# A change to a kernel

A Trainium2 kernel in raw Bass. Each change is traced through the code before it is run; then its result is given, and at the end why.

## The inputs

From the reference program:

~~~python
D_MODEL = 1024
BATCH = 1
SEQ = 512
DEPTH = 2
DEC_BATCH = 1
DEC_SEQ = 32
PAST_LEN = 128
CHUNK = 64
N_EVEN = (DEPTH + 1) // 2
N_ODD = DEPTH // 2
ALPHA = (2 * DEPTH) ** 0.25
BETA = (8 * DEPTH) ** -0.25
LN_EPS = 1e-5
D_MIX = D_MODEL
GLA_HEADS = 4
GLA_DV = D_MIX // 2 // GLA_HEADS
GLA_DK = GLA_DV // 2
GLA_GATE_RANK = 16
GLA_GATE_TAU = 16.0
POOL_GROUPS = 4
POOL_WIDTH = D_MIX // 2
POOL_CH = POOL_WIDTH // POOL_GROUPS
POOL_WINDOWS = (2, 4, 8, 16)
POOL_HIST = 15
D_IN_EVEN = 2 * GLA_HEADS * GLA_DK + 2 * GLA_HEADS * GLA_DV + GLA_GATE_RANK + POOL_WIDTH
MLA_HEADS = 8
MLA_NOPE = 64
MLA_ROPE = 32
MLA_V = 64
MLA_Q_RANK = 256
MLA_KV_RANK = 128
ROPE_THETA = 10000.0
ATTN_Q_BLOCK = 128
MLA_SCALE = (MLA_NOPE + MLA_ROPE) ** -0.5
GMLP_GROUPS = 4
GMLP_WIDTH = D_MIX - MLA_HEADS * MLA_V
GMLP_CH = GMLP_WIDTH // GMLP_GROUPS
GMLP_CHUNK = 128
D_IN_ODD = MLA_Q_RANK + MLA_KV_RANK + MLA_ROPE + 2 * GMLP_WIDTH
N_GROUPS = 4
EXPERTS_PER_GROUP = 8
TOP_K = 2
~~~

The reference program's inputs, by name, type and shape:

~~~text
x_prompt: float32 [1, 512, 1024]
x_sample: float32 [1, 32, 1024]
state_gla: float32 [1, 1, 4, 64, 128]
state_pool: float32 [1, 1, 15, 512]
cache_mla_ckv: float32 [1, 1, 128, 128]
cache_mla_kpe: float32 [1, 1, 128, 32]
w_in_even: float32 [1, 1024, 2064]
w_gate_up: float32 [1, 16, 256]
b_gate: float32 [1, 256]
gla_norm_g: float32 [1, 128]
pool_w: float32 [1, 4, 128, 128]
pool_scale: float32 [1, 512]
w_out_even: float32 [1, 1024, 1024]
w_in_odd: float32 [1, 1024, 1440]
mla_q_norm_g: float32 [1, 256]
mla_w_uq: float32 [1, 256, 768]
mla_kv_norm_g: float32 [1, 128]
mla_w_uk: float32 [1, 128, 512]
mla_w_uv: float32 [1, 128, 512]
gmlp_norm_g: float32 [1, 512]
gmlp_norm_b: float32 [1, 512]
gmlp_ws: float32 [1, 4, 128, 128]
gmlp_bs: float32 [1, 4, 128]
w_out_odd: float32 [1, 1024, 1024]
ln_mix_g: float32 [2, 1024]
ln_mix_b: float32 [2, 1024]
router_group_w: float32 [2, 1024, 4]
router_group_b: float32 [2, 4]
router_expert_w: float32 [2, 1024, 32]
router_expert_b: float32 [2, 32]
expert_w1: float32 [2, 32, 1024, 256]
expert_w3: float32 [2, 32, 1024, 256]
expert_w2: float32 [2, 32, 256, 1024]
ln_ffn_g: float32 [2, 1024]
ln_ffn_b: float32 [2, 1024]
~~~

## The kernel

This version passes the check below. Parts that the changes do not touch are left out, as marked.

~~~python
import concourse.bass as bass
from concourse import mybir
from contextlib import ExitStack
import numpy as np
F32 = mybir.dt.float32
I32 = mybir.dt.int32
U32 = mybir.dt.uint32
ALU = mybir.AluOpType
ACT = mybir.ActivationFunctionType
AX = mybir.AxisListType
P = 128
DM = 1024
KT = DM // P
SEQ, DEC, PAST = 512, 32, 128
TOK = SEQ + DEC
ROWS = [128, 128, 128, 128, 32]
NT = len(ROWS)
# ... lines 18 to 20 left out
NE, DE = 32, 256
NG, EPG = 4, 8
SLOTS = 64
OVER = 2 * TOK // SLOTS + 1
MAXB = NE + OVER
# ... lines 26 to 31 stand in the diff
AW, MW = QR + P + MR, 512
SCALE = float((MN + MR) ** -0.5)
GH, GK, GV, GR = 4, 64, 128, 16
def put(table, name, array):
    a = np.zeros((P, array.shape[1]), np.float32)
    a[:array.shape[0]] = array
    table[name] = a
def constant_table():
    c = {}
    i = np.arange(P)
    put(c, "ident", np.eye(P))
    put(c, "tri_strict", (i[:, None] < i[None, :]) * 1.0)
# ... lines 44 to 54 stand in the diff
    chunk = i // 64
    put(c, "gate_sum", ((i[:, None] <= i[None, :]) & (chunk[:, None] == chunk[None, :])) / 16.0)
# ... lines 57 to 61 left out
        before = (i[:, None] - P) > (i[None, :] - w)
# ... lines 63 to 66 left out
    pos = np.concatenate([np.arange(SEQ), PAST + np.arange(DEC)])
    pos = np.concatenate([pos, np.zeros(NT * P - TOK)]).astype(np.float32)
    ang = (pos[:, None] * inv[None, :]).astype(np.float32).reshape(NT, P, 16).transpose(1, 0, 2)
# ... lines 70 to 76 stand in the diff
    at, places = 0, {}
    for g in ("all", "route", "even", "rope"):
        first = at
# ... lines 80 to 84 left out
class Constants:
    def __init__(self, nc, ctx, S, group, name):
        first, width = S.places["group " + group]
        self.places, self.tile = S.places, ctx.enter_context(nc.sbuf_tensor(name, [P, width], F32))
        self.source = S.d["constants"][:, first:first + width]
# ... lines 90 to 92 left out
class Stage(ExitStack):
    def __init__(self, nc, prefix):
        super().__init__()
        self.nc, self.prefix, self.sems = nc, prefix, []
    def sb(self, name, shape, dt=F32):
        return self.enter_context(self.nc.sbuf_tensor(self.prefix + name, shape, dt))
    def sem(self, name):
        self.sems.append(self.nc.alloc_semaphore(self.prefix + "s_" + name))
        return self.sems[-1]
# ... lines 102 to 107 left out
class Chain:
    def __init__(self, sem):
        self.sem, self.n = sem, 0
    def inc(self, ins):
        ins.then_inc(self.sem, 1)
        self.n += 1
        return self.n
class Norm:
    def __init__(self, nc, sb, sem, name, ring=2, by_act=False):
        self.nc, self.ring = nc, ring
        self.by_act = by_act
        if by_act:
            self.neg, self.shift = sb(name + "_neg", [P, ring]), sb(name + "_shift", [P, ring])
            self.shifted, self.gained = sem(name + "_shifted"), sem(name + "_gained")
        self.g, self.b = sb(name + "_g", [P, DM]), sb(name + "_b", [P, DM])
        self.st, self.mv = sb(name + "_st", [P, ring, 12]), sb(name + "_mv", [P, ring, 2])
        self.ve, self.rstd = (sb(name + s, [P, ring]) for s in ("_ve", "_rstd"))
        self.var, self.root, self.centred, self.scaled, self.done = (sem(name + s) for s in ("_var", "_root", "_centred", "_scaled", "_done"))
        self.chain = Chain(sem(name + "_dve"))
    def link(self, dve, ins):
        dve.wait_ge(self.chain.sem, self.chain.inc(ins))
# ... lines 129 to 137 left out
        V, i = self.nc.vector, t % self.ring
# ... lines 139 to 147 left out
        V, i = self.nc.vector, t % self.ring
        V.scalar_tensor_tensor(src[0:n, :], src[0:n, :], self.mv[0:n, i, 0:1], self.g[0:n, :], ALU.subtract, ALU.mult).then_inc(self.centred, 1)
    def finish(self, dve, t, n, src, dst):
        V, i = self.nc.vector, t % self.ring
# ... lines 152 to 154 left out
    def scalar(self, act, t, n, src=None):
        A, i = self.nc.scalar, t % self.ring
# ... lines 157 to 177 left out
class Weights(Stage):
    W13, W2 = KT * 2 * DE, 2 * DM
    def __init__(self, nc, S, layer):
        super().__init__(nc, f"w{layer}_")
        self.S, self.layer, self.more = S, layer, None
        self.in13 = [self.sem(f"in13_{j}") for j in range(NBUF)]
        self.in2 = [self.sem(f"in2_{j}") for j in range(NBUF)]
    def place(self, m):
        return m % NBUF
    def turn(self, m):
        return m // NBUF + 1
# ... lines 189 to 195 left out
    def load13(self, sp, e, j):
        for i, name in enumerate(("expert_w1", "expert_w3")):
            sp.dma_start(self.w13(j)[:, i, :, :, :], self.S.d[name][self.layer, bass.ds(e, 1), :, :].rearrange("e (h p k) n -> p (e h) k n", h=2, k=4)).then_inc(self.in13[j], 16)
    def load2(self, sp, e, j):
        sp.dma_start(self.w2(j), self.S.d["expert_w2"][self.layer, bass.ds(e, 1), :, :].rearrange("e (p f) n -> p (e f) n", f=2)).then_inc(self.in2[j], 16)
    def load_first(self, sp, places):
# ... lines 202 to 207 stand in the diff
        for h, bank in enumerate((lower, upper)):
            for k in rows:
# ... lines 210 to 220 left out
        ins = V.scalar_tensor_tensor(s[0:n, cols], x_tok[0:n, t, cols], ALPHA, y, ALU.mult, ALU.add)
# ... lines 222 to 226 left out
    for _ in range(3):
# ... lines 228 to 231 left out
    def __init__(self, nc, sb, sem, name, ring):
        self.nc, self.ring = nc, ring
        self.g, self.b = sb(name + "_g", [P, DM]), sb(name + "_b", [P, DM])
        self.st, self.mv, self.rstd = sb(name + "_st", [P, ring, 12]), sb(name + "_mv", [P, ring, 2]), sb(name + "_rstd", [P, ring])
        self.half, self.tmp = sb(name + "_half", [P, ring]), sb(name + "_tmp", [P, ring])
        self.done = sem(name + "_done")
        self.chain = Chain(sem(name + "_dve"))
    def link(self, dve, ins):
        dve.wait_ge(self.chain.sem, self.chain.inc(ins))
    def statistics(self, dve, i, n, src):
        V, r = self.nc.vector, i % self.ring
# ... lines 243 to 248 left out
        V, r = self.nc.vector, i % self.ring
# ... lines 250 to 254 left out
        for h, bank in enumerate((lower, upper)):
# ... lines 256 to 262 left out
def even_mixer(nc, S, W):
    bank, x_tok, ident = S.bank, S.x_tok, S.ident("ident")
# ... lines 265 to 268 left out
    ORDER = [0, 4, 1, 2, 3]
    PLACE = [ORDER.index(t) for t in range(NT)]
# ... lines 271 to 276 stand in the diff
        w = [S.shared[:, c * KT * 512:(c + 1) * KT * 512].rearrange("p (k n) -> p k n", k=KT) for c in range(4)]
        wg = sb("wg", [P, KT, GR])
        wo = sb("wo", [P, KT, DM])
        xT = sb("xT", [P, KT, TOK])
# ... lines 281 to 303 left out
        rs, rh, rq = sb("rs", [P, GH]), sb("rh", [P, GH]), sb("rq", [P, GH])
# ... lines 305 to 308 left out
        ln = RowNorm(nc, sb, sem, "mix", 2)
# ... lines 310 to 312 left out
        w_in = [sem(f"w_in{c}") for c in range(4)]
        wo_in = sem("wo_in")
        p_xT, a_xT, p_g, a_g = sem("p_xT"), sem("a_xT"), sem("p_g"), sem("a_g")
        p_in, in_sb = sem("p_in"), sem("in_sb")
        p_z, a_gate, d_la, p_b, d_d, a_exp, d_q, p_s, d_s = (sem(x) for x in ("p_z", "a_gate", "d_la", "p_b", "d_d", "a_exp", "d_q", "p_s", "d_s"))
        p_k2, a_k2, p_mix, a_mix, p_pool, a_pool = (sem(x) for x in ("p_k2", "a_k2", "p_mix", "a_mix", "p_pool", "a_pool"))
        p_sps, p_oc, d_st, a_sq, a_er, d_o, p_c, a_c = (sem(x) for x in ("p_sps", "p_oc", "d_st", "a_sq", "a_er", "d_o", "p_c", "a_c"))
        p_y, d_y, d_zero, d_gn = sem("p_y"), sem("d_y"), sem("d_zero"), sem("d_gn")
        dch, ach = Chain(sem("d_chain")), Chain(sem("a_chain"))
        block = ctx.enter_context(nc.Block(no_gpsimd_drain=True))
        D = S.d
        @block.sync
        def _(sp):
            sp.dma_start(S.ident.tile[:], S.ident.source).then_inc(c_in, 16)
            sp.dma_start(x_tok[:, 0:2, :], D["x_prompt"][0, 0:256, :].rearrange("(t p) d -> p t d", p=P)).then_inc(x_in[0], 16)
            sp.dma_start(x_tok[:, 2:4, :], D["x_prompt"][0, 256:512, :].rearrange("(t p) d -> p t d", p=P)).then_inc(x_in[1], 16)
            sp.dma_start(x_tok[0:DEC, 4, :], D["x_sample"][0]).then_inc(x_in[2], 16)
            win = D["w_in_even"][0].rearrange("(k p) n -> p k n", p=P)
            sp.dma_start(wg[:], win[:, :, GCOL:GCOL + GR]).then_inc(g_in, 16)
            for c in range(4):
# ... lines 333 to 338 stand in the diff
                src = state_s if j == 1 else state
                for h in range(2):
                    sp.dma_start(dst[0, 0].rearrange("(m h) k v -> h k m v", h=2)[h], src[64 * h:64 * h + 64, :, h, :]).then_inc(S.out_done, 16)
            for j, t in enumerate(ORDER):
                sp.wait_ge(ln.done, j + 1)
# ... lines 344 to 347 left out
        def _(act):
# ... lines 349 to 399 left out
            for j, t in enumerate(ORDER):
# ... lines 401 to 433 left out
                ins.then_inc(a_sq, 1)
                if ahead:
# ... lines 436 to 441 stand in the diff
            def link(ins):
                dve.wait_ge(dch.sem, dch.inc(ins))
# ... lines 444 to 519 left out
        def _(pool):
            for j, dst in ((1, S.o["pool_state_sample"]), (4, S.o["pool_state_prompt"])):
                n = ROWS[ORDER[j]]
                pool.wait_ge(in_sb, 4 * j + 4)
                pool.dma_start(dst[0, 0], xp[n - 15:n, j % 4, :]).then_inc(S.out_pool, 16)
            pool.wait_ge(S.out_pool, 32)
        @block.tensor
        def _(pe):
# ... lines 528 to 611 left out
            for j, t in enumerate(ORDER):
# ... lines 613 to 676 left out
                pe.wait_ge(d_o, j + 1)
                pe.wait_ge(a_pool, j + 1)
                for m in range(4):
# ... lines 680 to 685 stand in the diff
    FIRST, FW = [0, AW, AW + MW], [AW, MW, MW]
    KPOS = [0, 128, 256, 384, SEQ + PAST]
    with Stage(nc, "m1_") as ctx:
        sb = ctx.sb
        qT = sb("qT", [P, MH, TOK])
        kT = sb("kT", [P, MH, KEYS])
        val = sb("val", [P, NT + 1, MH * MV])
# ... lines 693 to 740 left out
            dch, ach, gch = Chain(sem("d_chain")), Chain(sem("a_chain")), Chain(sem("g_chain"))
# ... lines 742 to 837 left out
                def link(ins):
                    dve.wait_ge(dch.sem, dch.inc(ins))
# ... lines 840 to 1001 left out
        with Stage(nc, "m1a_") as ac:
# ... lines 1003 to 1011 left out
            free = S.shared[:, 2 * (W.W13 + W.W2):]
            catP = free[:, 0:KT * P].rearrange("p (k n) -> p k n", k=KT)
            ln = RowNorm(nc, ab, sem, "mix", 2)
            wo_in, ln_in = sem("wo_in"), sem("ln_in")
# ... lines 1016 to 1021 stand in the diff
            N_ITEMS = len(items)
            block = ac.enter_context(nc.Block(no_gpsimd_drain=True))
            @block.sync
            def _(sp):
# ... lines 1026 to 1031 stand in the diff
                    sp.dma_start(S.x_rows.rearrange("(t h) c -> t (h c)", h=2)[t * P:t * P + n, :], x_tok[0:n, t, :]).then_inc(S.x_stored, 16)
            @block.tensor
            def _(pe):
# ... lines 1035 to 1041 left out
                def turn(i):
                    t, h = items[i]
                    n = ROWS[t]
                    pe.wait_ge(a_p, i + 1)
                    if i >= 2:
                        pe.wait_ge(d_pT, i - 1)
                    for b, (_, at, rows) in enumerate(KB[t]):
                        mm = T.transpose(bank[3 + i % 2][0:rows, b * P:b * P + n], pr[0:n, i % 3, b * P:b * P + rows], ident[0:n, 0:n])
                    mm.then_inc(p_pT, 1)
# ... lines 1051 to 1112 left out
                pe.wait_ge(a_u, NT)
                sample_products(range(4, 8))
# ... lines 1115 to 1120 stand in the diff
                def turned_u(t, source):
                    n = ROWS[t]
# ... lines 1123 to 1132 left out
                for i, (t, h) in enumerate(items):
# ... lines 1134 to 1140 left out
                        turned_u(t - 1, 6)
                    if t >= 1 and h == 3:
# ... lines 1143 to 1148 stand in the diff
                def link(ins):
                    dve.wait_ge(dch.sem, dch.inc(ins))
# ... lines 1151 to 1211 left out
            def _(pool):
                pool.wait_ge(ln.done, NT)
def moe(nc, S, W):
    bank, x_tok, ident, gates = S.bank, S.x_tok, S.ident("ident"), S.gates
    layer, place, turn = W.layer, W.place, W.turn
    LAST = [place(PEELED), place(PEELED + 1)]
    L = f"l{layer}_"
    with Stage(nc, L) as ctx:
        sb = ctx.sb
        W.more = sb("more", [P, (NBUF - 2) * (W.W13 + W.W2)])
# ... lines 1222 to 1234 stand in the diff
            gi = rb("r_gi", [P, NT, 8], U32)
            gsel = rb("r_gsel", [P, NT])
            pen = rb("r_pen", [P, NT, NG])
            em = rb("r_em", [P, NT, NE])
# ... lines 1239 to 1243 left out
            dv = rb("r_dv", [P, NT])
            ed = rb("r_ed", [P, NT])
# ... lines 1246 to 1263 stand in the diff
            nblk = rb("r_nblk", [NE, 1])
            nblkb = rb("r_nblkb", [NE, P])
            bend = rb("r_bend", [NE, 1])
            cmpb = rb("r_cmpb", [NE, OVER])
            base = rb("r_base", [P, NE])
# ... lines 1269 to 1423 stand in the diff
                link(V.tensor_scalar(tmp1[:, 0:OVER // 2], C("pairs")[0:1, :], nb1[:], None, ALU.is_lt))
                link(V.reduce_sum(nb1[:], tmp1[:, 0:OVER // 2], AX.X))
                V.tensor_scalar(meta[:, MAXB:MAXB + 1], nb1[:], 2.0, float(NE - 4), ALU.mult, ALU.add)
# ... lines 1427 to 1445 stand in the diff
            sil = eb("e_sil", [SLOTS, 2, DE])
# ... lines 1447 to 1459 stand in the diff
                for m in range(NBUF, PEELED + 2):
                    j = place(m)
# ... lines 1462 to 1472 left out
                        W.load2(sp, e, LAST[j])
            @block.gpsimd
# ... lines 1475 to 1483 stand in the diff
                    pool.wait_ge(xT_ps, m + 1)
                    nc.gpsimd.tensor_copy(gcur[:, j:j + 1], gidx[:, bass.ds(m, 1)]).then_inc(g_cp, 1)
                    pool.wait_ge(g_cp, m + 1)
                    pool.sem_inc(going, 1)
# ... lines 1488 to 1645 left out
def combine(nc, S, layer, turned=None):
    bank, x_tok, ident, gates = S.bank, S.x_tok, S.ident("ident"), S.gates
    with Stage(nc, f"c{layer}_") as cc:
        cb, cs = cc.sb, cc.sem
        yin = cb("y", [P, 3, 2, DM])
        s = cb("s", [P, NT, DM])
        ln = Norm(nc, cb, cs, "ffn", ring=NT, by_act=True)
        y_in = [cs(f"y_in{j}") for j in range(3)]
        ln_w, summed, first, p_xT, a_xT = cs("ln_w"), cs("summed"), cs("first"), cs("p_xT"), cs("a_xT")
        block = cc.enter_context(nc.Block(no_gpsimd_drain=True))
# ... lines 1656 to 1674 left out
            def turn(t):
                n = ROWS[t]
                for h in range(2):
                    act.wait_ge(p_xT, 2 * t + h + 1)
                    A.activation(turned[0][:, 4 * h:4 * h + 4, t * P:t * P + n],
                                 bank[(2 * t + h) % 4][:].rearrange("p (k n) -> p k n", k=4)[:, :, 0:n], ACT.Copy).then_inc(a_xT, 1)
# ... lines 1681 to 1689 left out
        def _(dve):
            V = nc.vector
            for t, n in enumerate(ROWS):
                src = s[0:n, t, :]
# ... lines 1694 to 1700 stand in the diff
                ln.vector(dve, t, n, s[:, t, :], x_tok[:, t, :])
        @block.gpsimd
        def _(pool):
            pool.wait_ge(ln_w, 32)
            for t, n in enumerate(ROWS):
                ln.pool(pool, t, n, s[:, t, :], x_tok[:, t, :])
            pool.wait_ge(ln.done, NT)
# ... lines 1708 to 1722 left out
        S = State()
        S.d, S.o, S.places = d, o, places
        S.x_tok = ctx.enter_context(nc.sbuf_tensor("x_tok", [P, NT, DM], F32))
        S.ident = Constants(nc, ctx, S, "all", "ident")
        S.bank = [ctx.enter_context(nc.psum_tensor(f"bank{i}", [P, 512], F32)) for i in range(8)]
        S.shared = ctx.enter_context(nc.sbuf_tensor("shared", [P, max(4 * KT * 512, 2 * (Weights.W13 + Weights.W2) + KT * TOK)], F32))
        S.gates = ctx.enter_context(nc.sbuf_tensor("gates", [P, NT, 2], F32))
        S.out_done = ctx.enter_context(nc.semaphore("out_done"))
        S.x_stored = ctx.enter_context(nc.semaphore("x_stored"))
        S.out_pool = ctx.enter_context(nc.semaphore("out_pool"))
        S.x_rows = nc.dram_tensor("x_rows", [2 * TOK, HALF], F32, kind="Internal").ap()
        S.y_rows = nc.dram_tensor("y_rows", [4 * TOK, HALF], F32, kind="Internal").ap()
        S.y_pairs = S.y_rows.rearrange("(t k h) c -> t k (h c)", k=2, h=2)
        S.OUT_ODD = 16 * (4 + 2 * NT + 1)
# ... lines 1737 to 1745 left out
            def _(sp):
                sp.wait_ge(S.out_done, S.OUT_ODD + 16 * NT)
                sp.wait_ge(S.out_pool, 32)
# ... lines 1749 to 1776 left out
~~~

## The check

Each version is built for the chip and then run in the instruction-level simulator with its race detector on. The run must end, and the outputs must be finite and agree with the reference within bounds. A version can fail by a data race, a semaphore race, a deadlock, NaN or inf, wrong values, a read of memory that it has not written, or a refusal by the build. The simulator fills memory that was never written with NaN and refuses most reads of bytes that still belong to an earlier tile. The race detector takes semaphore waits and drains, with what follows from them, as order. Queue order serves between TensorE's matmuls and transposes, except in the row-tile case below; on another engine it does not order a compute instruction's write after an earlier compute instruction's read, whatever the distance. It also counts as data races, when nothing orders them, two engines on one PSUM bank and 32-partition quadrant, reads included; two matmuls from different row tiles of one tiling mode into one bank and quadrant; and two Pool instructions in which different Q7 cores both read or both write the same 16 partitions, the cores being counted from each operand's start partition. A wait on an engine's compute instruction covers its earlier compute instructions. Most reads of SBUF or PSUM bytes last written under another tensor's name are refused, padding included.

## Change 1, to the kernel above

~~~diff
--- before.py
+++ after.py
@@ -26,6 +26,8 @@
 NBUF = 6
 PEELED = 28
 BIG = 1e30
+ABSENT = 131072.0
+ORDERS = [[4, 0, 1, 2, 3], [0, 1, 2, 3, 4]]
 HALF = DM // 2
 MH, MN, MR, MV = 8, 64, 32, 64
 QW, QR = MN + MR, 256
@@ -44,11 +46,11 @@
     put(c, "tri_incl", (i[:, None] <= i[None, :]) * 1.0)
     put(c, "ones", np.ones((P, P)))
     put(c, "iota", np.tile(np.arange(P)[None, :], (P, 1)))
-    put(c, "iota_slot", np.tile((np.arange(P) % SLOTS)[None, :], (P, 1)))
     tok = np.arange(NT)[None, :] * P + i[:, None]
     valid = tok < TOK
     put(c, "valid", valid * 1.0)
-    put(c, "assignment", ((2 * tok[:, :, None] + np.arange(2) + 1) * valid[:, :, None]).reshape(P, 2 * NT))
+    for layer, order in enumerate(ORDERS):
+        put(c, f"assignment{layer}", (4 * tok[:, order, None] + 2 * np.arange(2) - ABSENT).reshape(P, 2 * NT))
     put(c, "fills", np.tile(np.arange(9)[None, :] * SLOTS, (P, 1)))
     put(c, "pairs", np.tile(np.arange(OVER // 2)[None, :] * 2.0, (P, 1)))
     put(c, "half", (i[:, None] >= SLOTS) * 1.0)
@@ -70,7 +72,7 @@
     put(c, "upto", (i[:, None] <= i[None, :]) * 1.0)
     put(c, "cos", np.cos(ang).reshape(P, NT * 16))
     put(c, "sin", np.sin(ang).reshape(P, NT * 16))
-    groups = {"all": ["ident"], "route": ["tri_strict", "tri_incl", "ones", "iota", "iota_slot", "valid", "assignment", "fills", "pairs", "half"],
+    groups = {"all": ["ident"], "route": ["tri_strict", "tri_incl", "ones", "iota", "valid", "assignment0", "assignment1", "fills", "pairs", "half"],
               "rope": ["cos", "sin", "upto"]}
     groups["even"] = [n for n in c if all(n not in g for g in groups.values())]
     c = {n: c[n] for g in ("all", "route", "even", "rope") for n in groups[g]}
@@ -202,6 +204,46 @@
         for m in places:
             self.load13(sp, m, m)
             self.load2(sp, m, m)
+class Logits:
+    FIRST = 2 * (Weights.W13 + Weights.W2)
+    def __init__(self, nc, S, W, order, banks):
+        self.nc, self.S, self.W, self.order, self.banks = nc, S, W, order, banks
+        part = S.shared[:, self.FIRST:]
+        self.ring = part[:, 0:2 * KT * P].rearrange("p (i k n) -> p i k n", i=2, k=KT)
+        self.wr = part[:, 2 * KT * P:2 * KT * P + KT * (NG + NE)].rearrange("p (k n) -> p k n", k=KT)
+        self.loaded, self.turned, self.copied, self.ready = (W.sem("logits_" + x) for x in ("loaded", "turned", "copied", "ready"))
+    def load(self, sp):
+        layer = self.W.layer
+        sp.dma_start(self.wr[:, :, 0:NG], self.S.d["router_group_w"][layer].rearrange("(k p) n -> p k n", p=P)).then_inc(self.loaded, 16)
+        sp.dma_start(self.wr[:, :, NG:], self.S.d["router_expert_w"][layer].rearrange("(k p) n -> p k n", p=P)).then_inc(self.loaded, 16)
+    def turn(self, pe, i):
+        t = self.order[i]
+        n = ROWS[t]
+        for h in range(2):
+            m = 2 * i + h
+            if m >= 4:
+                pe.wait_ge(self.copied, m - 3)
+            for q in range(4):
+                k = 4 * h + q
+                mm = self.nc.tensor.transpose(self.S.bank[self.banks[m % 4]][:, q * P:q * P + n], self.S.x_tok[0:n, t, k * P:(k + 1) * P], self.S.ident("ident")[0:n, 0:n])
+            mm.then_inc(self.turned, 1)
+    def copy(self, act, i):
+        n = ROWS[self.order[i]]
+        for h in range(2):
+            m = 2 * i + h
+            act.wait_ge(self.turned, m + 1)
+            if i >= 2 and h == 0:
+                act.wait_ge(self.ready, i - 1)
+            self.nc.scalar.activation(self.ring[:, i % 2, 4 * h:4 * h + 4, 0:n], self.S.bank[self.banks[m % 4]][:].rearrange("p (k n) -> p k n", k=4)[:, :, 0:n],
+                                      ACT.Copy).then_inc(self.copied, 1)
+    def product(self, pe, i):
+        n = ROWS[self.order[i]]
+        if i == 0:
+            pe.wait_ge(self.loaded, 32)
+        pe.wait_ge(self.copied, 2 * i + 2)
+        for k in range(KT):
+            mm = self.nc.tensor.matmul(self.S.bank[7][0:n, i * 36:(i + 1) * 36], self.ring[:, i % 2, k, 0:n], self.wr[:, k, :], start=(k == 0), stop=(k == KT - 1))
+        mm.then_inc(self.ready, 1)
 def out_products(T, lower, upper, t, catT, wo, rows):
     n = ROWS[t]
     if t < 4:
@@ -271,6 +313,7 @@
     NCH = [1 if t == 4 else 2 for t in ORDER]
     CDONE = [sum(NCH[:j]) for j in range(NT + 1)]
     OUT_BANKS = [(2, 3), (0, 1), (2, 3), (0, 1), (2, 3)]
+    R = W.logits = Logits(nc, S, W, ORDERS[0], [0, 1, 4, 5])
     with Stage(nc, "m0_") as ctx:
         sb, sem = ctx.sb, ctx.sem
         C = Constants(nc, ctx, S, "even", "m0_const")
@@ -333,6 +376,7 @@
                 sp.dma_start(w[c], win[:, :, COLS[c]:COLS[c] + 512]).then_inc(w_in[c], 16)
             sp.dma_start(wo[:], D["w_out_even"][0].rearrange("(k p) n -> p k n", p=P)).then_inc(wo_in, 16)
             sp.wait_ge(p_in, 4 * NT)
+            R.load(sp)
             W.load_first(sp, range(2))
             for j, dst in ((1, S.o["gla_state_sample"]), (4, S.o["gla_state_prompt"])):
                 sp.wait_ge(d_st, CDONE[j + 1])
@@ -436,6 +480,8 @@
                     evacuate(ahead, 3)
                 act.wait_ge(p_c, j + 1)
                 A.activation(cat(j)[:, 0:4, :], bank[6][:].rearrange("p (g n) -> p g n", g=4)[:, :, 0:n], ACT.Copy, scale=gn[:, 0:1]).then_inc(a_c, 1)
+            for i in range(NT - 1):
+                R.copy(act, i)
         @block.vector
         def _(dve):
             V = nc.vector
@@ -680,6 +726,15 @@
                     mm = T.transpose(bank[6][:, m * P:m * P + n], co[0:n, m * P:(m + 1) * P], ident[0:n, 0:n])
                 mm.then_inc(p_c, 1)
             out_heads(4)
+            pe.wait_ge(d_y, 4)
+            pe.wait_ge(d_st, CDONE[NT])
+            pe.wait_ge(d_o, NT)
+            for i in range(NT):
+                if i < NT - 1:
+                    pe.wait_ge(ln.done, PLACE[R.order[i]] + 1)
+                    R.turn(pe, i)
+                if i > 0:
+                    R.product(pe, i - 1)
 def odd_mixer(nc, S, W):
     bank, x_tok, ident, D = S.bank, S.x_tok, S.ident("ident"), S.d
     KEYS = SEQ + PAST + DEC
@@ -1016,6 +1071,7 @@
             p_s, d_nb, a_p, p_pT, d_pT, p_o, d_att, p_u, a_u, p_att, a_att, p_y, d_y = (
                 sem(x) for x in ("p_s", "d_nb", "a_p", "p_pT", "d_pT", "p_o", "d_att", "p_u", "a_u", "p_att", "a_att", "p_y", "d_y"))
             dch = Chain(sem("d_chain"))
+            R = W.logits = Logits(nc, S, W, ORDERS[1], [3, 4, 5, 6])
             items = [(t, h) for t in range(NT) for h in range(MH)]
             KB = [[(k, k * P, P) for k in range(t + 1)] for t in range(4)] + [[(4, SEQ, PAST), (5, SEQ + PAST, DEC)]]
             WIDTH = [sum(r for _, _, r in b) for b in KB]
@@ -1026,6 +1082,7 @@
                 sp.dma_start(wo[:], D["w_out_odd"][0].rearrange("(k p) n -> p k n", p=P)).then_inc(wo_in, 16)
                 sp.dma_start(ln.g[:], D["ln_mix_g"][1:2, :].to_broadcast([P, DM])).then_inc(ln_in, 16)
                 sp.dma_start(ln.b[:], D["ln_mix_b"][1:2, :].to_broadcast([P, DM])).then_inc(ln_in, 16)
+                R.load(sp)
                 W.load_first(sp, range(2))
                 for t, n in enumerate(ROWS):
                     sp.wait_ge(ln.done, t + 1)
@@ -1115,6 +1172,14 @@
                 turn_att(LAST, 1)
                 pe.wait_ge(a_att, NT)
                 sample_products(range(0, 4)).then_inc(p_y, 1)
+                pe.wait_ge(d_pT, N_ITEMS)
+                pe.wait_ge(d_y, 4)
+                for i in range(NT):
+                    if i < NT - 1:
+                        pe.wait_ge(ln.done, i + 1)
+                        R.turn(pe, i)
+                    if i > 0:
+                        R.product(pe, i - 1)
             @block.scalar
             def _(act):
                 A = nc.scalar
@@ -1143,6 +1208,8 @@
                         turned_att(t - 1, 7)
                 turned_u(NT - 1, 0)
                 turned_att(NT - 1, 1)
+                for i in range(NT - 1):
+                    R.copy(act, i)
             @block.vector
             def _(dve):
                 V = nc.vector
@@ -1222,13 +1289,14 @@
         meta = sb("meta", [1, 64], I32)
         gidx = sb("gidx", [P, MAXB + 2], I32)
         sidx = sb("sidx", [P, MAXB + 2], I32)
+        xg = sb("e_xg", [P, 2, HALF])
+        gcur = sb("e_gcur", [P, 2], I32)
         with Stage(nc, L) as rc:
             rb, rs = rc.sb, rc.sem
             C = Constants(nc, rc, S, "route", L + "const")
-            xT = S.shared[:, 2 * (W.W13 + W.W2):2 * (W.W13 + W.W2) + KT * TOK].rearrange("p (k n) -> p k n", k=KT)
-            wr = rb("r_w", [P, KT, NG + NE])
+            R = W.logits
+            SAMPLE, FINAL = R.order.index(4), NT - 1
             bias = rb("r_b", [P, NG + NE])
-            lT = rb("r_lT", [NG + NE, TOK])
             lg = rb("r_lg", [P, NT, NG + NE])
             g8 = rb("r_g8", [P, NT, 8])
             gm = rb("r_gm", [P, NT, 8])
@@ -1246,18 +1314,12 @@
             rden = rb("r_rden", [P, NT])
             oh = rb("r_oh", [P, NT, 2, NE])
             A = rb("r_A", [P, NT, NE])
-            pre = rb("r_pre", [P, NT + 1, NE])
-            rank = rb("r_rank", [P, NT * NE], I32)
-            fl = rb("r_fl", [P, NT * NE], I32)
-            po = rb("r_po", [P, NT * NE], I32)
-            blk = rb("r_blk", [P, NT, NE])
-            pos = rb("r_pos", [P, NT, NE])
             prod = rb("r_prod", [P, NT, 2, NE])
-            later = prod[:, :, 0, :]
-            bsel = rb("r_bsel", [P, 2 * NT])
+            rank, blk, later, bsel = (rb("r_" + x, [P, 2 * NT]) for x in ("rank", "blk", "later", "bsel"))
+            ranki, fl, po = (rb("r_" + x, [P, 2 * NT], I32) for x in ("ranki", "fl", "po"))
             psel = rb("r_psel", [P, 2 * NT])
-            free = xT.rearrange("p k n -> p (k n)")
-            widths = [2 * NT * P, 2 * NT * MAXB, 2 * NT * MAXB]
+            free = S.shared[:, R.FIRST:]
+            widths = [2 * NT * SLOTS, 2 * NT * MAXB, 2 * NT * MAXB]
             ohp, ohb, val = (free[:, sum(widths[:i]):sum(widths[:i + 1])].rearrange("p (i n) -> p i n", i=2 * NT) for i in range(3))
             cnt = rb("r_cnt", [NE, 1])
             cmp9 = rb("r_cmp9", [NE, 9])
@@ -1269,155 +1331,155 @@
             row = rb("r_row", [1, 64])
             tmp1 = rb("r_tmp1", [1, 64])
             nb1 = rb("r_nb1", [1, 1])
-            vf = rb("r_vf", [P, MAXB])
-            pad = rb("r_pad", [P, MAXB])
-            vi = rb("r_vi", [P, MAXB], I32)
-            gf = rb("r_gf", [P, MAXB])
-            w_in, p_tr, a_xT = rs("w_in"), rs("p_tr"), rs("a_xT")
-            p_log, d_lT, p_lg, d_ready, p_ready = rs("p_log"), rs("d_lT"), rs("p_lg"), rs("d_ready"), rs("p_ready")
-            a_ready, dch = rs("a_ready"), Chain(rs("d_chain"))
+            tok2 = rb("r_tok2", [P, MAXB], I32)
+            w_in = rs("w_in")
+            d_top, p_count, d_blocks, p_base, d_over, p_over, d_place, p_place, a_ready, a_exp = (
+                rs(x) for x in ("d_top", "p_count", "d_blocks", "p_base", "d_over", "p_over", "d_place", "p_place", "a_ready", "a_exp"))
+            xg_zero = rs("xg_zero")
+            dch = Chain(rs("d_chain"))
             block = rc.enter_context(nc.Block(no_gpsimd_drain=True))
             @block.sync
             def _(sp):
-                sp.dma_start(C.tile[:], C.source).then_inc(w_in, 16)
-                sp.dma_start(wr[:, :, 0:NG], S.d["router_group_w"][layer].rearrange("(k p) n -> p k n", p=P)).then_inc(w_in, 16)
-                sp.dma_start(wr[:, :, NG:], S.d["router_expert_w"][layer].rearrange("(k p) n -> p k n", p=P)).then_inc(w_in, 16)
                 sp.dma_start(bias[:, 0:NG], S.d["router_group_b"][layer:layer + 1, :].to_broadcast([P, NG])).then_inc(w_in, 16)
                 sp.dma_start(bias[:, NG:], S.d["router_expert_b"][layer:layer + 1, :].to_broadcast([P, NE])).then_inc(w_in, 16)
+                sp.dma_start(C.tile[:], C.source).then_inc(w_in, 16)
                 W.load_first(sp, range(2, NBUF))
+            @block.gpsimd
+            def _(pool):
+                nc.gpsimd.memset(xg[:], 0.0).then_inc(xg_zero, 1)
+                nc.gpsimd.memset(gcur[:], 0).then_inc(xg_zero, 1)
+                pool.wait_ge(xg_zero, 2)
             @block.tensor
             def _(pe):
-                for t, n in enumerate(ROWS):
-                    for h in range(2):
-                        i = 2 * t + h
-                        if i >= 4:
-                            pe.wait_ge(a_xT, i - 3)
-                        for q in range(4):
-                            k = 4 * h + q
-                            mm = nc.tensor.transpose(bank[i % 4][:, q * P:q * P + n], x_tok[0:n, t, k * P:(k + 1) * P], ident[0:n, 0:n])
-                        mm.then_inc(p_tr, 1)
-                pe.wait_ge(a_xT, 2 * NT)
-                pe.wait_ge(w_in, 80)
-                for h in range(2):
-                    for k in range(KT):
-                        mm = nc.tensor.matmul(bank[4 + h][0:NG + NE, 0:TOK // 2], wr[:, k, :], xT[:, k, h * (TOK // 2):(h + 1) * (TOK // 2)],
-                                              start=(k == 0), stop=(k == KT - 1))
-                    mm.then_inc(p_log, 1)
-                pe.wait_ge(d_lT, 2)
-                for t, n in enumerate(ROWS):
-                    mm = nc.tensor.transpose(bank[6][0:n, t * 36:(t + 1) * 36], lT[:, t * P:t * P + n], ident[0:36, 0:36])
-                mm.then_inc(p_lg, 1)
-                pe.wait_ge(d_ready, 1)
-                nc.tensor.matmul(bank[0][:, 0:NT * NE], C("tri_strict"), A[:].rearrange("p t e -> p (t e)"), start=True, stop=False)
-                mm = nc.tensor.matmul(bank[0][:, 0:NT * NE], C("ones"), pre[:, 0:NT, :].rearrange("p t e -> p (t e)"), start=False, stop=True)
-                mm = nc.tensor.matmul(bank[1][0:NE, 0:1], pre[:, NT, :], C("ones")[:, 0:1], start=True, stop=True)
-                mm.then_inc(p_ready, 1)
-                pe.wait_ge(d_ready, 2)
-                nc.tensor.matmul(bank[2][:, 0:NE], nblkb[:], C("tri_strict")[0:NE, 0:NE], start=True, stop=True)
-                nc.tensor.matmul(bank[3][0:NE, 0:1], C("tri_incl")[0:NE, 0:NE], nblk[:], start=True, stop=True).then_inc(p_ready, 1)
-                pe.wait_ge(d_ready, 3)
-                nc.tensor.matmul(bank[4][0:1, 0:OVER], C("ones")[0:NE, 0:1], cmpb[:], start=True, stop=True).then_inc(p_ready, 1)
-                pe.wait_ge(d_ready, 4)
-                for i in range(2 * NT):
-                    mm = nc.tensor.matmul(bank[5][:, 0:MAXB], ohp[:, i, :], val[:, i, :], start=(i == 0), stop=(i == 2 * NT - 1))
-                mm.then_inc(p_ready, 1)
+                T = nc.tensor
+                R.turn(pe, FINAL)
+                R.product(pe, FINAL)
+                pe.wait_ge(w_in, 48)
+                pe.wait_ge(d_top, 1)
+                for i in range(FINAL):
+                    T.matmul(bank[1][0:NE, 0:1], A[:, i, :], C("ones")[:, 0:1], start=(i == 0), stop=False)
+                T.matmul(bank[0][:, 0:FINAL * NE], C("tri_strict"), A[:, 0:FINAL, :].rearrange("p t e -> p (t e)"), start=True, stop=False, skip_group_check=True)
+                for i in range(FINAL):
+                    T.matmul(bank[0][:, (i + 1) * NE:NT * NE].rearrange("p (t e) -> p t e", e=NE), C("ones"),
+                             A[:, i:i + 1, :].to_broadcast([P, NT - 1 - i, NE]), start=False, stop=False, skip_group_check=True)
+                pe.wait_ge(d_top, 2)
+                T.matmul(bank[1][0:NE, 0:1], A[:, FINAL, :], C("ones")[:, 0:1], start=False, stop=True).then_inc(p_count, 1)
+                T.matmul(bank[0][:, FINAL * NE:NT * NE], C("tri_strict"), A[:, FINAL, :], start=False, stop=True, skip_group_check=True).then_inc(p_count, 1)
+                pe.wait_ge(d_blocks, 1)
+                T.matmul(bank[2][:, 0:NE], nblkb[:], C("tri_strict")[0:NE, 0:NE], start=True, stop=True).then_inc(p_base, 1)
+                T.matmul(bank[3][0:NE, 0:1], C("tri_incl")[0:NE, 0:NE], nblk[:], start=True, stop=True).then_inc(p_base, 1)
+                for half in range(2):
+                    pe.wait_ge(d_place, half + 1)
+                    for i in range(NT * half, NT * (half + 1)):
+                        mm = T.matmul(bank[5][0:SLOTS, 0:MAXB], ohp[:, i, :], val[:, i, :], start=(i == 0), stop=(i == 2 * NT - 1))
+                mm.then_inc(p_place, 1)
+                pe.wait_ge(d_over, 1)
+                T.matmul(bank[4][0:1, 0:OVER], C("ones")[0:NE, 0:1], cmpb[:], start=True, stop=True).then_inc(p_over, 1)
             @block.scalar
             def _(act):
-                for i in range(2 * NT):
-                    t, h = i // 2, i % 2
-                    n = ROWS[t]
-                    act.wait_ge(p_tr, i + 1)
-                    nc.scalar.activation(xT[:, 4 * h:4 * h + 4, t * P:t * P + n],
-                                         bank[i % 4][:].rearrange("p (k n) -> p k n", k=4)[:, :, 0:n], ACT.Copy).then_inc(a_xT, 1)
-                act.wait_ge(a_ready, 1)
-                nc.scalar.activation(ge[:], ge[:], ACT.Exp).then_inc(p_lg, 1)
-                nc.scalar.activation(ed[:], dv[:], ACT.Exp).then_inc(p_lg, 1)
+                R.copy(act, FINAL)
+                for s in (slice(0, FINAL), slice(FINAL, NT)):
+                    act.wait_ge(a_ready, 1 if s.start == 0 else 2)
+                    nc.scalar.activation(ge[:, s, :], ge[:, s, :], ACT.Exp).then_inc(a_exp, 1)
+                    nc.scalar.activation(ed[:, s], dv[:, s], ACT.Exp).then_inc(a_exp, 1)
             @block.vector
             def _(dve):
                 V = nc.vector
                 def link(ins):
                     dve.wait_ge(dch.sem, dch.inc(ins))
-                for h in range(2):
-                    dve.wait_ge(p_log, h + 1)
-                    V.tensor_copy(lT[:, h * (TOK // 2):(h + 1) * (TOK // 2)], bank[4 + h][0:36, 0:TOK // 2]).then_inc(d_lT, 1)
                 link(V.memset(g8[:], -BIG))
                 link(V.memset(lg[:], 0.0))
-                dve.wait_ge(p_lg, 1)
-                dve.wait_ge(w_in, 80)
-                V.tensor_tensor(lg[:, 0:4, :], bank[6][:, 0:144].rearrange("p (t n) -> p t n", t=4),
-                                bias[:].unsqueeze(1).to_broadcast([P, 4, 36]), ALU.add)
-                link(V.tensor_tensor(lg[0:DEC, 4, :], bank[6][0:DEC, 144:180], bias[0:DEC, :], ALU.add))
-                link(V.tensor_copy(g8[:, :, 0:NG], lg[:, :, 0:NG]))
-                for t in range(NT):
-                    ins = V.max(gm[:, t, :], g8[:, t, :])
+                dve.wait_ge(w_in, 48)
+                def choose(first, last):
+                    s, c = slice(first, last), last - first
+                    dve.wait_ge(R.ready, last)
+                    if first <= SAMPLE < last:
+                        ins = V.tensor_tensor(lg[0:DEC, SAMPLE, :], bank[7][0:DEC, SAMPLE * 36:(SAMPLE + 1) * 36], bias[0:DEC, :], ALU.add)
+                    full = [i for i in range(first, last) if i != SAMPLE]
+                    if full:
+                        a, b = full[0], full[-1] + 1
+                        ins = V.tensor_tensor(lg[:, a:b, :], bank[7][:, a * 36:b * 36].rearrange("p (t n) -> p t n", n=36),
+                                              bias[:].unsqueeze(1).to_broadcast([P, b - a, 36]), ALU.add)
+                    link(ins)
+                    link(V.tensor_copy(g8[:, s, 0:NG], lg[:, s, 0:NG]))
+                    for i in range(first, last):
+                        ins = V.max(gm[:, i, :], g8[:, i, :])
+                    link(ins)
+                    for i in range(first, last):
+                        ins = V.max_index(gi[:, i, :], gm[:, i, :], g8[:, i, :])
+                    link(ins)
+                    link(V.tensor_copy(gsel[:, s], gi[:, s, 0]))
+                    link(V.tensor_tensor(pen[:, s, :], C("iota")[:, 0:NG].unsqueeze(1).to_broadcast([P, c, NG]),
+                                         gsel[:, s].unsqueeze(2).to_broadcast([P, c, NG]), ALU.not_equal))
+                    for i in range(first, last):
+                        ins = V.scalar_tensor_tensor(em[:, i, :].rearrange("p (g e) -> p g e", g=NG), pen[:, i, :].unsqueeze(2).to_broadcast([P, NG, EPG]),
+                                                     -BIG, lg[:, i, NG:].rearrange("p (g e) -> p g e", g=NG), ALU.mult, ALU.add)
+                    link(ins)
+                    for i in range(first, last):
+                        ins = V.max(ev[:, i, :], em[:, i, :])
+                    link(ins)
+                    for i in range(first, last):
+                        ins = V.max_index(ei[:, i, :], ev[:, i, :], em[:, i, :])
+                    link(ins)
+                    link(V.tensor_copy(esel[:, s, :], ei[:, s, 0:2]))
+                    for k in range(2):
+                        ins = V.tensor_tensor(oh[:, s, k, :], C("iota")[:, 0:NE].unsqueeze(1).to_broadcast([P, c, NE]),
+                                              esel[:, s, k:k + 1].to_broadcast([P, c, NE]), ALU.is_equal)
+                    link(ins)
+                    if first <= SAMPLE < last:
+                        link(V.tensor_scalar(oh[:, SAMPLE, :, :], oh[:, SAMPLE, :, :], C("valid")[:, 4:5], None, ALU.mult))
+                    link(V.tensor_tensor(A[:, s, :], oh[:, s, 0, :], oh[:, s, 1, :], ALU.add))
+                    dve.sem_inc(d_top, 1)
+                    V.tensor_tensor(ge[:, s, :], g8[:, s, 0:NG], gm[:, s, 0:1].to_broadcast([P, c, NG]), ALU.subtract)
+                    V.tensor_tensor(dv[:, s], ev[:, s, 1], ev[:, s, 0], ALU.subtract).then_inc(a_ready, 1)
+                choose(0, FINAL)
+                choose(FINAL, NT)
+                dve.wait_ge(p_count, 1)
+                link(V.tensor_copy(cnt[:], bank[1][0:NE, 0:1]))
+                link(V.tensor_scalar(cmp9[:], C("fills")[0:NE, :], cnt[:], None, ALU.is_lt))
+                link(V.reduce_sum(nblk[:], cmp9[:, 1:9], AX.X))
+                V.tensor_copy(nblkb[:], nblk[:].to_broadcast([NE, P])).then_inc(d_blocks, 1)
+                dve.wait_ge(p_count, 2)
+                for k in range(2):
+                    ins = V.tensor_tensor(prod[:, :, k, :], oh[:, :, k, :], bank[0][:, 0:NT * NE].rearrange("p (t e) -> p t e", e=NE), ALU.mult)
                 link(ins)
-                for t in range(NT):
-                    ins = V.max_index(gi[:, t, :], gm[:, t, :], g8[:, t, :])
-                link(ins)
-                link(V.tensor_copy(gsel[:], gi[:, :, 0]))
-                link(V.tensor_tensor(pen[:], C("iota")[:, 0:NG].unsqueeze(1).to_broadcast([P, NT, NG]),
-                                     gsel[:].unsqueeze(2).to_broadcast([P, NT, NG]), ALU.is_equal))
-                link(V.tensor_scalar(pen[:], pen[:], BIG, -BIG, ALU.mult, ALU.add))
-                for t in range(NT):
-                    ins = V.tensor_tensor(em[:, t, :].rearrange("p (g e) -> p g e", g=NG), lg[:, t, NG:].rearrange("p (g e) -> p g e", g=NG),
-                                          pen[:, t, :].unsqueeze(2).to_broadcast([P, NG, EPG]), ALU.add)
-                link(ins)
-                for t in range(NT):
-                    ins = V.max(ev[:, t, :], em[:, t, :])
-                link(ins)
-                for t in range(NT):
-                    ins = V.max_index(ei[:, t, :], ev[:, t, :], em[:, t, :])
-                link(ins)
-                V.tensor_tensor(ge[:], g8[:, :, 0:NG], gm[:, :, 0:1].to_broadcast([P, NT, NG]), ALU.subtract)
-                link(V.tensor_tensor(dv[:], ev[:, :, 1], ev[:, :, 0], ALU.subtract))
-                link(V.tensor_copy(esel[:], ei[:, :, 0:2]))
-                dve.sem_inc(a_ready, 1)
-                for k in range(2):
-                    ins = V.tensor_tensor(oh[:, :, k, :], C("iota")[:, 0:NE].unsqueeze(1).to_broadcast([P, NT, NE]),
-                                          esel[:, :, k:k + 1].to_broadcast([P, NT, NE]), ALU.is_equal)
-                link(ins)
-                for k in range(2):
-                    ins = V.tensor_tensor(oh[:, :, k, :], oh[:, :, k, :], C("valid").unsqueeze(2).to_broadcast([P, NT, NE]), ALU.mult)
-                link(ins)
-                link(V.tensor_tensor(A[:], oh[:, :, 0, :], oh[:, :, 1, :], ALU.add))
-                link(V.memset(pre[:, 0, :], 0.0))
-                for t in range(NT):
-                    link(V.tensor_tensor(pre[:, t + 1, :], pre[:, t, :], A[:, t, :], ALU.add))
-                dve.sem_inc(d_ready, 1)
-                dve.wait_ge(p_lg, 3)
+                link(V.reduce_sum(rank[:].rearrange("p (t k) -> p t k", k=2), prod[:], AX.X))
+                link(V.tensor_copy(ranki[:], rank[:]))
+                V.tensor_scalar(fl[:], ranki[:], 6, None, ALU.arith_shift_right)
+                link(V.tensor_scalar(po[:], ranki[:], SLOTS - 1, None, ALU.bitwise_and))
+                V.tensor_copy(blk[:], fl[:])
+                link(V.tensor_copy(psel[:], po[:]))
+                V.tensor_tensor(ohp, C("iota")[:, 0:SLOTS].unsqueeze(1).to_broadcast([P, 2 * NT, SLOTS]),
+                                psel[:].unsqueeze(2).to_broadcast([P, 2 * NT, SLOTS]), ALU.is_equal)
+                dve.wait_ge(p_base, 1)
+                link(V.scalar_tensor_tensor(base[:], C("iota")[:, 0:NE], -1.0, bank[2][:, 0:NE], ALU.mult, ALU.add))
+                link(V.tensor_tensor(prod[:].rearrange("p t k e -> p (t k) e"), oh[:].rearrange("p t k e -> p (t k) e"),
+                                     base[:].unsqueeze(1).to_broadcast([P, 2 * NT, NE]), ALU.mult))
+                link(V.reduce_sum(later[:].rearrange("p (t k) -> p t k", k=2), prod[:], AX.X))
+                link(V.scalar_tensor_tensor(later[:], blk[:], float(NE - 1), later[:], ALU.add, ALU.add))
+                link(V.scalar_tensor_tensor(later[:], blk[:], 1.0, later[:], ALU.is_ge, ALU.mult))
+                link(V.tensor_tensor(bsel[:], later[:], esel[:].rearrange("p t k -> p (t k)"), ALU.add))
+                for half in range(2):
+                    s = slice(NT * half, NT * (half + 1))
+                    link(V.tensor_tensor(ohb[:, s, :], C("iota")[:, 0:MAXB].unsqueeze(1).to_broadcast([P, NT, MAXB]),
+                                         bsel[:, s].unsqueeze(2).to_broadcast([P, NT, MAXB]), ALU.is_equal))
+                    V.tensor_tensor(val[:, s, :], ohb[:, s, :], C(f"assignment{layer}")[:, s].unsqueeze(2).to_broadcast([P, NT, MAXB]), ALU.mult).then_inc(d_place, 1)
+                dve.wait_ge(p_base, 2)
+                link(V.tensor_copy(bend[:], bank[3][0:NE, 0:1]))
+                V.tensor_scalar(cmpb[:], C("iota")[0:NE, 0:OVER], bend[:], None, ALU.is_ge).then_inc(d_over, 1)
+                dve.wait_ge(a_exp, 4)
                 V.tensor_scalar(rden[:], ed[:], 1.0, None, ALU.add)
                 link(V.reduce_sum(gp[:], ge[:], AX.X))
                 link(V.tensor_tensor(rden[:], rden[:], gp[:], ALU.mult))
                 link(V.reciprocal(gates[:, :, 0], rden[:]))
                 link(V.tensor_tensor(gates[:, :, 1], gates[:, :, 0], ed[:], ALU.mult))
-                dve.wait_ge(p_ready, 1)
-                link(V.tensor_copy(cnt[:], bank[1][0:NE, 0:1]))
-                link(V.tensor_scalar(cmp9[:], C("fills")[0:NE, :], cnt[:], None, ALU.is_lt))
-                link(V.reduce_sum(nblk[:], cmp9[:, 1:9], AX.X))
-                V.tensor_copy(nblkb[:], nblk[:].to_broadcast([NE, P])).then_inc(d_ready, 1)
-                link(V.tensor_copy(rank[:], bank[0][:, 0:NT * NE]))
-                V.tensor_scalar(fl[:], rank[:], 6, None, ALU.arith_shift_right)
-                link(V.tensor_scalar(po[:], rank[:], SLOTS - 1, None, ALU.bitwise_and))
-                dve.wait_ge(p_ready, 2)
-                link(V.tensor_copy(bend[:], bank[3][0:NE, 0:1]))
-                V.tensor_scalar(cmpb[:], C("iota")[0:NE, 0:OVER], bend[:], None, ALU.is_ge).then_inc(d_ready, 1)
-                V.tensor_copy(pos[:].rearrange("p t e -> p (t e)"), po[:])
-                link(V.tensor_copy(blk[:].rearrange("p t e -> p (t e)"), fl[:]))
-                link(V.scalar_tensor_tensor(base[:], C("iota")[:, 0:NE], -1.0, bank[2][:, 0:NE], ALU.mult, ALU.add))
-                link(V.scalar_tensor_tensor(later, blk[:], float(NE - 1), base[:].unsqueeze(1).to_broadcast([P, NT, NE]), ALU.add, ALU.add))
-                link(V.scalar_tensor_tensor(blk[:], blk[:], 1.0, later, ALU.is_ge, ALU.mult))
-                link(V.tensor_tensor(blk[:], blk[:], C("iota")[:, 0:NE].unsqueeze(1).to_broadcast([P, NT, NE]), ALU.add))
-                for src, dst in ((blk, bsel), (pos, psel)):
-                    for k in range(2):
-                        ins = V.tensor_tensor(prod[:, :, k, :], oh[:, :, k, :], src[:], ALU.mult)
-                    link(ins)
-                    link(V.reduce_sum(dst[:].rearrange("p (t k) -> p t k", k=2), prod[:], AX.X))
-                V.tensor_tensor(ohp, C("iota_slot").unsqueeze(1).to_broadcast([P, 2 * NT, P]),
-                                psel[:].unsqueeze(2).to_broadcast([P, 2 * NT, P]), ALU.is_equal)
-                link(V.tensor_tensor(ohb, C("iota")[:, 0:MAXB].unsqueeze(1).to_broadcast([P, 2 * NT, MAXB]),
-                                     bsel[:].unsqueeze(2).to_broadcast([P, 2 * NT, MAXB]), ALU.is_equal))
-                V.tensor_tensor(val, ohb, C("assignment").unsqueeze(2).to_broadcast([P, 2 * NT, MAXB]), ALU.mult).then_inc(d_ready, 1)
-                dve.wait_ge(p_ready, 3)
+                dve.wait_ge(p_place, 1)
+                for h in range(2):
+                    ins = V.tensor_scalar(sidx[SLOTS * h:SLOTS * (h + 1), 0:MAXB], bank[5][0:SLOTS, 0:MAXB], ABSENT + h, None, ALU.add)
+                link(ins)
+                link(V.tensor_scalar(tok2[:], sidx[:, 0:MAXB], 2, 1, ALU.arith_shift_right, ALU.logical_shift_left))
+                link(V.tensor_scalar(gidx[:, 0:MAXB], tok2[:], C("half"), None, ALU.add))
+                dve.wait_ge(p_over, 1)
                 link(V.tensor_copy(row[:, 0:OVER], bank[4][0:1, 0:OVER]))
                 link(V.tensor_scalar(tmp1[:, 0:OVER], row[:, 0:OVER], float(NE), None, ALU.is_lt))
                 link(V.reduce_sum(nb1[:], tmp1[:, 0:OVER], AX.X))
@@ -1427,19 +1489,8 @@
                 V.tensor_scalar(meta[:, MAXB + 1:MAXB + 2], nb1[:], 2.0, float(NE - 2 - PEELED), ALU.mult, ALU.add)
                 V.tensor_copy(meta[:, 0:NE], C("iota")[0:1, 0:NE])
                 link(V.tensor_scalar(meta[:, NE:MAXB], row[:, 0:OVER], float(NE - 1), None, ALU.min))
-                dve.wait_ge(p_ready, 4)
-                V.tensor_scalar(vf[:], bank[5][:, 0:MAXB], -1.0, None, ALU.add)
-                link(V.tensor_scalar(pad[:], bank[5][:, 0:MAXB], 0.5, 131072.0, ALU.is_lt, ALU.mult))
-                link(V.tensor_tensor(vf[:], vf[:], pad[:], ALU.add))
-                link(V.tensor_copy(vi[:], vf[:]))
-                link(V.tensor_scalar(vi[:], vi[:], -2, None, ALU.bitwise_and))
-                link(V.tensor_copy(gf[:], vi[:]))
-                V.tensor_scalar(gidx[:, 0:MAXB], gf[:], C("half"), None, ALU.add)
-                link(V.tensor_scalar(vf[:], vf[:], 2.0, None, ALU.mult))
-                link(V.tensor_scalar(sidx[:, 0:MAXB], vf[:], C("half"), None, ALU.add))
         with Stage(nc, L) as ec:
             eb, es = ec.sb, ec.sem
-            xg = eb("e_xg", [P, 2, HALF])
             xTs = eb("e_xT", [P, 2, 4, P])
             up = eb("e_up", [SLOTS, 2, 512])
             hsum = eb("e_hsum", [SLOTS, 2, 512])
@@ -1447,13 +1498,12 @@
             hid = eb("e_hid", [SLOTS, 2, DE])
             hidT = eb("e_hidT", [P, 2, 2, SLOTS])
             ysb = eb("e_y", [P, 2, HALF])
-            gcur = eb("e_gcur", [P, 2], I32)
             scur = eb("e_scur", [P, 2], I32)
             xg_in = [es(f"xg_in{j}") for j in range(2)]
             y_out = [es(f"y_out{j}") for j in range(2)]
             xT_ps, xT_sb, h_ps, h_up, h_sum = es("xT_ps"), es("xT_sb"), es("h_ps"), es("h_up"), es("h_sum")
             h_sil, hid_sb, hT_ps, hT_sb, y_ps, y_sb = es("h_sil"), es("hid_sb"), es("hT_ps"), es("hT_sb"), es("y_ps"), es("y_sb")
-            xg_zero, going, g_cp, s_cp = es("xg_zero"), es("going"), es("g_cp"), es("s_cp")
+            going, g_cp, s_cp = es("going"), es("g_cp"), es("s_cp")
             block = ec.enter_context(nc.Block(no_gpsimd_drain=True))
             @block.sync
             def _(sp):
@@ -1475,9 +1525,7 @@
             def _(pool):
                 tail = pool.value_load(meta[0:1, MAXB:MAXB + 1], min_val=NE - 4, max_val=MAXB - 4)
                 pool.wait_ge(S.x_stored, 16 * NT * (layer + 1))
-                nc.gpsimd.memset(xg[:], 0.0).then_inc(xg_zero, 1)
-                pool.wait_ge(xg_zero, 1)
-                nc.gpsimd.memset(gcur[:], 0).then_inc(xT_ps, 2)
+                pool.sem_inc(xT_ps, 2)
                 gather_bound, scatter_bound = pool.to_reg(2 * TOK - 1), pool.to_reg(4 * TOK - 1)
                 def gather(b, j):
                     m = b + j
@@ -1694,7 +1742,7 @@
                 dve.wait_ge(y_in[t % 3], 16 * (t // 3 + 1))
                 dve.wait_ge(first, t + 1)
                 for k in range(2):
-                    ln.link(dve, V.scalar_tensor_tensor(src, yin[0:n, t % 3, k, :], gates[0:n, t, k:k + 1], src, ALU.mult, ALU.add))
+                    ln.link(dve, V.scalar_tensor_tensor(src, yin[0:n, t % 3, k, :], gates[0:n, ORDERS[layer].index(t), k:k + 1], src, ALU.mult, ALU.add))
                 dve.sem_inc(summed, 1)
                 if t == 0:
                     dve.wait_ge(ln_w, 32)
~~~

### Trace

1. Hunks in order.
   - Constants: `iota_slot` and `assignment` go. `ABSENT`, `ORDERS` and `assignment0/1` (no valid factor) come.
   - New class `Logits`: ring and `wr` in `S.shared` from FIRST, four turn banks, products in bank 7, semaphores loaded, turned, copied, ready.
   - Even mixer: `R.load`, ACT copies and PE turns and products for i = 0..3, banks 0, 1, 4, 5.
   - Odd mixer: the same with banks 3, 4, 5, 6.
   - Router: xg and gcur move out with their memsets. Tiles shrink to [P, 10]. The logits of position 4 finish here. `choose` runs twice. Counts, ranks, placement and indices are rewritten.
   - Expert stage: `xT_ps` is raised by `pool.sem_inc`.
   - Combine: gates are indexed through `ORDERS`.

2. Space in shared. FIRST = 2*(4096 + 2048) = 12288 floats. The ring takes 2048 and wr 8*36 = 288, ending at 14624. The tensor is max(16384, 12288 + 4352) = 16640 wide, so both fit. In the even mixer this lies over `w[3]` (12288 to 16384). `sp.wait_ge(p_in, 4 * NT)` stands before `R.load(sp)` and counts the input products, and ACT writes the ring after later PE turns. The overlap is ordered as far as the printed lines go.

3. catP in the odd mixer is `free[:, 0:1024]`, which is ring slot 0. Can `R.copy(act, 0)` overwrite it while PE reads it? ACT waits for `turned`, raised by a transpose issued after `sample_products`. The Trainium skill's TensorE page says matmuls start and complete in program order, so the reads are over. wr at offset 2048 clears catP. Other users of this area would be in left-out lines.

4. Ring counts. For i = 0 and 1, ACT needs turned 1..4. For i = 2, m = 4: PE waits copied 1 before reusing the first bank, and ACT waits ready 1 before reusing slot 0. For i = 3, ACT waits ready 2. Product 3 waits copied 8 and brings ready to 4. In the router i = 4: m = 8 waits copied 5, m = 9 waits copied 6, ACT waits turned 9 and ready 3, and the product waits copied 10. Every count is reachable, with no cycle.

5. Bank 7 accumulation. Each product begins with start=True, which the Trainium skill's PSUM page says clears only bits over bank × quadrants. Groups 0..3 are finished when group 4 starts, so their data survive. Is access to the bank ordered between engines? When the router block begins, ready is already 4. DVE runs `choose(0, FINAL)`, whose `dve.wait_ge(R.ready, last)` is ready ≥ 4, satisfied at once. Its only other outside wait is `dve.wait_ge(w_in, 48)`, DMAs. It then reads `bank[7][0:DEC, ...]` and `bank[7][:, a * 36:b * 36]`.

6. Meanwhile PE runs `R.turn(pe, FINAL)` and `R.product(pe, FINAL)`. The product writes `bank[7][0:n, 144:180]`. Its waits are `copied` 10, raised by ACT, and none on DVE. ACT's `R.copy` waits turned 9, 10 and ready 3, also nothing from DVE. `pe.wait_ge(d_top, 1)` comes after the product. In the other direction DVE needs only ready 4, and ready 5 is awaited only in `choose(FINAL, NT)`. So neither the DVE reads before the product nor the product before the reads is forced.

7. Do columns or quadrants part them? Layer 0: SAMPLE = 0, the reads cover 0:36 on 32 partitions and 36:144 on all 128; position 4 is tile 3, n = 128, so all four quadrants of bank 7 are shared. Layer 1: position 4 is the sample tile, n = 32, and the reads of 0:144 on all partitions share quadrant 0. Disjoint columns do not help: the PSUM page says the same bank × quadrant collides even at different addresses. The old code read bank 6 only after `p_lg`, raised by its last transpose. This conflict stays open.

8. Banks 0 and 1 in the router. Turns m = 8, 9 use banks[0] and banks[1]: 0, 1 in layer 0 and 3, 4 in layer 1. ACT's reads end before copied 10, which PE awaits before counting. DVE reads bank 1 after p_count 1, when PE's next write is bank 0, and bank 0 after p_count 2. Both close. In the bank 0 group, every later matmul has start=False over bits cleared once, giving earlier-tile sums plus the strict triangle.

9. Placement buffers. ohp 640, ohb 500 and val 500 floats total 1640 and cover the ring. DVE writes ohp after p_count 2, raised after the last product. The order holds. DVE reads of ge and ed wait a_exp 4.

10. Index arithmetic. A real assignment gives 4*tok + 2k - 131072; adding ABSENT + h gives sidx = 4*tok + 2k + h. Shifting right by 2 and left by 1 gives 2*tok, plus half. Empty slots give 131072, past 4*TOK - 1 = 2175. These agree with y_rows.

11. Rows past the sample. Partitions 32..127 at SAMPLE have oh multiplied by valid, so rank = 0, blk = 0, later = 0. But `bsel` adds unmasked esel; lg there is 0, so esel falls in group 0. psel = 0, so ohp and ohb are one for slot 0 of an early expert block. The assignment constant no longer has the valid factor, so val there is about 4*tok - 131072. The old mask on assignment made this zero. Bank 5's entry for that slot collects many large negatives, which corrupts the index of a real token or an empty slot. This is a second fault, met after the placement product.

12. xg and gcur: Pool memsets them under their new stage names and waits `xg_zero` 2; the router block ends before use. `pool.sem_inc(xT_ps, 2)` restores the count of 2. Gates use the position index on both sides.

13. Weighing. The bank 7 conflict stands in layer 0's router before any index exists and does not depend on a left-out line inside the printed router block. The unmasked rows spoil values later. The forecast is a PSUM data race between the last logits product and the first `choose`, with wrong indices behind it.

Verdict before the run: it fails with a data race (chance of passing: 4 in 100).

### Result

The version failed with a data race.

~~~text
PsumBankConflict: PSUM bank conflict (core 0): DVE READ(bank7) and the earlier PE WRITE(bank7) both use PSUM bank 7, partitions 0-31, and nothing orders them: the earlier instruction is PE instruction #579 and engine DVE is only synchronized with PE instructions through #563.
Prior Instruction I-1647 :  PE Matmult out=[dt.float32@bank7_set+144:[[512, 128], [1, 36]]] in=[dt.float32@shared_set+14588:[[16640, 128], [1, 36]], dt.float32@shared_set+13184:[[16640, 128], [1, 128]]] start_tensor_calc=False stop_tensor_calc=True tile_size=(128, 128) tile_position=(0, 0)  update:S[w0_s_logits_ready]++1
Current Instruction I-1700 : DVE TensorTensor wait:S[w0_s_logits_ready]>=4 out=[dt.float32@l0_r_lg_set:[[180, 32], [1, 36]]] in=[dt.float32@bank7_set:[[512, 32], [1, 36]], dt.float32@l0_r_b_set:[[36, 32], [1, 36]]] op=AluOpType.add 
~~~

## Trying a fix

Steps 5 to 7 found it: the write is the last product's `bank7_set+144`, PE #579; the read is the first `choose`, with `S[w0_s_logits_ready]>=4`. Bank 6, idle in the router, parts them and keeps the overlap. Step 11's unmasked assignments get their valid factor back.

~~~diff
--- before.py
+++ after.py
@@ -51,5 +51,5 @@
     put(c, "valid", valid * 1.0)
     for layer, order in enumerate(ORDERS):
-        put(c, f"assignment{layer}", (4 * tok[:, order, None] + 2 * np.arange(2) - ABSENT).reshape(P, 2 * NT))
+        put(c, f"assignment{layer}", ((4 * tok[:, order, None] + 2 * np.arange(2) - ABSENT) * valid[:, order, None]).reshape(P, 2 * NT))
     put(c, "fills", np.tile(np.arange(9)[None, :] * SLOTS, (P, 1)))
     put(c, "pairs", np.tile(np.arange(OVER // 2)[None, :] * 2.0, (P, 1)))
@@ -243,5 +243,5 @@
         pe.wait_ge(self.copied, 2 * i + 2)
         for k in range(KT):
-            mm = self.nc.tensor.matmul(self.S.bank[7][0:n, i * 36:(i + 1) * 36], self.ring[:, i % 2, k, 0:n], self.wr[:, k, :], start=(k == 0), stop=(k == KT - 1))
+            mm = self.nc.tensor.matmul(self.S.bank[7 if i < NT - 1 else 6][0:n, i * 36:(i + 1) * 36], self.ring[:, i % 2, k, 0:n], self.wr[:, k, :], start=(k == 0), stop=(k == KT - 1))
         mm.then_inc(self.ready, 1)
 def out_products(T, lower, upper, t, catT, wo, rows):
@@ -1394,10 +1394,11 @@
                     s, c = slice(first, last), last - first
                     dve.wait_ge(R.ready, last)
+                    logits = bank[7 if last < NT else 6]
                     if first <= SAMPLE < last:
-                        ins = V.tensor_tensor(lg[0:DEC, SAMPLE, :], bank[7][0:DEC, SAMPLE * 36:(SAMPLE + 1) * 36], bias[0:DEC, :], ALU.add)
+                        ins = V.tensor_tensor(lg[0:DEC, SAMPLE, :], logits[0:DEC, SAMPLE * 36:(SAMPLE + 1) * 36], bias[0:DEC, :], ALU.add)
                     full = [i for i in range(first, last) if i != SAMPLE]
                     if full:
                         a, b = full[0], full[-1] + 1
-                        ins = V.tensor_tensor(lg[:, a:b, :], bank[7][:, a * 36:b * 36].rearrange("p (t n) -> p t n", n=36),
+                        ins = V.tensor_tensor(lg[:, a:b, :], logits[:, a * 36:b * 36].rearrange("p (t n) -> p t n", n=36),
                                               bias[:].unsqueeze(1).to_broadcast([P, b - a, 36]), ALU.add)
                     link(ins)
~~~

Positions 0 to 3 stay in bank 7; position 4 is written and read in bank 6, which neither the router's turns nor its counts use. Its read waits for ready 5, so no count changes. The valid factor makes padded rows add zero to bank 5, leaving empty slots at `ABSENT`. No tile grows. The odd mixer, which this run never reached, may still hide a conflict in banks 3 to 6, some of whose users are left out. Chance of passing: 82 in 100.

The patched version passed the check.

The run confirms that both mixers, the routers and combine raise no objection, with the outputs inside the bounds; the patched version was not run on a chip. The patch cures the fault: position 4 is written and read in bank 6, with no wait added, so the overlap with `choose(0, FINAL)` stays. It gives up only bank 6 in the router. No run tested the `valid` factor alone, so its need rests on step 11.

## Why change 1 failed

The deciding rule is in the Trainium skill's PSUM page: two engines on one bank and 32-partition quadrant need an order, even at different columns. Before the change a single `dve.wait_ge(p_lg, 1)`, met only after the last transpose into bank 6, covered all the logits that DVE read there.

A chip would be harmed whenever the two overlap: the PSUM page measured TensorE writes against VectorE reads, disjoint columns included, raising `PSUM_COLLISION` (status 1004), with colliding reads returning mostly wrong data. No chip run of this kernel is shown.

The trace in hindsight. The trace's forecast was right, and steps 5 to 7 decided it. Step 9 is false in "cover the ring": 640 + 500 + 500 = 1640 floats, while the ring is 2048, so the last 408 stay uncovered; its order argument stands. Step 12 is wrong that xg and gcur get new stage names: the outer, router and expert stages all use the prefix `L`, and the strings `e_xg` and `e_gcur` are kept, so only the stage that holds them changes. Step 11's second fault was not reached in the failing run. The patched version mends it with `* valid[:, order, None]`, which makes those rows' values zero. Steps 2 and 3 rested partly on left-out lines about who else uses `S.shared`. The passing run shows no checker objection there.

To carry over. When one of several products into a PSUM bank is moved past the point where another engine starts reading earlier columns of that bank, check by bank and quadrant that something orders the late write and the early read, or give the late product another bank or quadrant, as this patch does. A count reached by the earlier products does not cover the later one.
